# A change to a kernel

A Trainium2 kernel in raw Bass. Each change is traced through the code before it is run; then its result is given, and at the end why.

## The inputs

From the reference program:

~~~python
D_MODEL = 1024
BATCH = 1
SEQ = 512
DEPTH = 2
HEAD_DIM = 64
RET_HEADS = 8
DIL_HEADS = 8
SB_HEADS = D_MODEL // HEAD_DIM
RET_WIDTH = RET_HEADS * HEAD_DIM
DIL_WIDTH = DIL_HEADS * HEAD_DIM
SB_WIDTH = SB_HEADS * HEAD_DIM
HYB_IN = 4 * RET_WIDTH + 3 * DIL_WIDTH
D_FF = 2816
BLOCK = 128
RET_CHUNK = 128
RET_ROPE_THETA = 10000.0
ROPE_THETA = 500000.0
ROPE_DIM = HEAD_DIM // 4
DILATED_PATTERNS = ((128, 1), (512, 4), (2048, 16))
NORM_EPS = 1e-6
GN_EPS = 1e-5
N_EVEN = (DEPTH + 1) // 2
N_ODD = DEPTH // 2
MIX_WIDTH = D_MODEL
POOL_WIDTH = D_MODEL // 2
POOL_WINDOWS = (2, 4, 8, 16)
POOL_GROUPS = len(POOL_WINDOWS)
POOL_GC = POOL_WIDTH // POOL_GROUPS
NSA_HEADS = (MIX_WIDTH - POOL_WIDTH) // HEAD_DIM
KV_GROUPS = 2
HEADS_PER_GROUP = NSA_HEADS // KV_GROUPS
N_BRANCH = 3
CMP_LEN = 32
CMP_STRIDE = 16
SEL_LEN = 64
SEL_TOPN = 16
WINDOW = 512
Q_BLOCK = 128
D_FF_2 = 4 * D_MODEL
ROPE_THETA_2 = 10000.0
EPS = 1e-6
NEG = -1e30
FORCED_SCORE = 1e4
def setup_inputs(seed=0):
    out = dict(first_inputs(seed))
    for name, value in second_inputs(seed + 1).items():
        if name != "x":
            out[name + "_2"] = value
    return out
def setup_inputs(seed=0):
    import zlib
    import numpy as np
    out = dict(_drawn_inputs(seed))
    spreads = {}
    factors = {'ffn1_norm': 3.903,
     'ffn2_norm': 5.185,
     'ret_gn': 6.666,
     'final_norm': 2.67,
     'b_mod_2': 2.736,
     'norm1_2': 6.794,
     'q_norm_2': 8.0,
     'k_norm_2': 8.0}
    for name, (base, spread) in spreads.items():
        noise = np.random.default_rng([zlib.crc32(name.encode()), seed]).standard_normal(out[name].shape)
        drawn = base * np.exp(spread * noise) if base else spread * noise
        out[name] = __import__('jax').numpy.asarray(drawn.astype(out[name].dtype))
    for name, factor in factors.items():
        out[name] = (out[name] * factor).astype(out[name].dtype)
    return out
~~~

## The kernel

This version passes the check below. Parts that the changes do not touch are left out, as marked.

~~~python
from contextlib import ExitStack
import numpy as np
import concourse.bass as bass
from concourse import mybir
P = 128
SEQ = 512
D = 1024
KC = D // P
TB = SEQ // P
HD = 64
DEPTH = 2
D_FF = 2816
D_FF_2 = 4096
RET_W = 512
SLAB = 2048
FF_CHUNKS = D_FF // P
FF2_HALF = D_FF_2 // P // 2
N_CMP, CMP_LEN, CMP_STRIDE = 31, 32, 16
# ... lines 19 to 27 left out
CONST_COLS = {}
PARAM_COLS = {}
def layout(table, items):
    at = 0
# ... lines 32 to 35 left out
N_CONST = layout(CONST_COLS, [
    ("ones", P), ("bones", P), ("ident", P), ("rot", P), ("rot_dil", P), ("neg_tri", P), ("neg_one", P),
    ("strict", P), ("cos", SEQ), ("sin", SEQ), ("cos_dil", SEQ), ("sin_dil", SEQ),
    ("mask_causal", SEQ), ("mask_dil", SEQ), ("cos_cmp", 32), ("sin_cmp", 32), ("mask_cmp", TB * 32),
# ... lines 40 to 42 left out
N_PARAM = layout(PARAM_COLS, [
    ("norms", len(NORMS) * KC), ("col_d", 1), ("ret_gn", 4), ("c", KC), ("b_mod", DEPTH * 48), ("pool_scale", DEPTH * 4),
    ("q_norm", DEPTH), ("k_norm", DEPTH * 3), ("pe", DEPTH * 2 * CMP_LEN),
])
class Cursor:
    def __init__(self):
        self.slab = 0
        self.proj = 0
# ... lines 51 to 65 left out
        self.ret = 0
        self.retg = 0
        self.att = 0
        self.attg = 0
        self.yt = 0
# ... lines 71 to 77 stand in the diff
    if pairs < 2:
        for i in range(lo, hi):
            step(i, i)
        return
    with eng.Fori(0, pairs) as t:
# ... lines 83 to 86 left out
def hybrid_stack_kernel(nc, A, out, stop=None):
    def slab_cols(w, c0, c1):
        return ("cols", w, c0, c1)
    phases = []
# ... lines 91 to 97 left out
    for l in range(L):
        ffn(3 * l, wslice("ffn1_w_in", l), wslice("ffn1_w_out", l))
        phases.append(("norm", 3 * l + 1, None))
        if l % 2 == 0:
# ... lines 102 to 105 left out
            phases.append(("projT", w, [0, 256, 512], 8, None))
            turn(0, 1, of=of)
            phases.append(("projT", w, [768], 14, None))
            turn(2, 3, of=of)
            phases.append(("projT", w, [1536], 16, None))
# ... lines 111 to 116 left out
            for i in range(3):
                phases.append(("projT", w, [2048 + 256 * i], 8 + 2 * i, None))
                phases.append(("group_norm", i))
            phases.append(("projT", w, [2816], 14, None))
            phases.append(("group_norm", 3))
            turn(0, 1, of=of)
            phases.append(("projV", w, [3072], 0))
            turn(2, 3, 4, of=of)
            phases.append(("projV", w, [3328], 1))
# ... lines 126 to 128 left out
        else:
            w = A["sb_w_in"][0]
            for half in range(2):
                o = 512 * half
                phases.append(("projT", w, [o, o + 256, 1024 + o, 1280 + o], 8, HD ** -0.5))
                phases.append(("projV", w, [2048 + o, 2304 + o], 0))
# ... lines 135 to 138 left out
    for l in range(L):
# ... lines 140 to 142 left out
        phases.append(("projT", w, [1024, 1280], 16, None))
        phases.append(("nsa_pre", l, 0))
        phases.append(("projG", w, [1792], l))
        phases.append(("nsa_pre", l, 1))
        phases.append(("projT", w, [512], 12, None))
# ... lines 148 to 160 stand in the diff
            phases.append(("proj", "relu2", [("row", wslice("w_ff1_2", l), half * FF2_HALF * P)] * (FF2_HALF // 2)))
            phases.append(("outp", wslice("w_ff2_2", l), half * FF2_HALF, FF2_HALF // 2, ("mod", l, 5), "act"))
    if stop is not None:
# ... lines 164 to 170 stand in the diff
        place = [16512]
        def sb(name, shape, dt=F32, at=None):
            words = int(np.prod(shape[1:]))
            offset = place[0] if at is None else at
            t = nc.alloc_sbuf_tensor_at(name, shape, dt, offset=offset)
            if at is None:
# ... lines 177 to 182 left out
        w_hi = sb("w_hi", [P, 2, SLAB], F32R)
        w_lo = sb("w_lo", [P, 2, SLAB], F32R)
        h_hi = sb("h_hi", [P, KC, SEQ], F32R)
        h_lo = sb("h_lo", [P, KC, SEQ], F32R)
# ... lines 187 to 201 left out
        gates = sb("gates", [P, TB, 24])
# ... lines 203 to 216 left out
        ps = ctx.enter_context(nc.psum_tensor("ps", [P, 8, SEQ], F32))
        mod_rows = nc.dram_tensor("mod_rows", (DEPTH * 6, D), F32, kind="Internal").ap()
        def C(name, lo=0, n=None):
            at, width = CONST_COLS[name]
            return consts[:, at + lo:at + (width if n is None else lo + n)]
        def PR(name, i, n=1):
            at, _ = PARAM_COLS[name]
# ... lines 224 to 243 left out
        def load_slab(sp, i, e, fill):
            if not isinstance(i, int) or i >= 2:
                sp.wait_ge(s["w_lo_done"], i - 1)
            for dst, src in fill(raw[:, e % 2]):
                sp.dma_start(dst, src).then_inc(w_loaded[e % 2], 16)
        def split_hi(eng, i, e):
            eng.wait_ge(w_loaded[e % 2], i * 16 + (32 - 16 * (e % 2)))
            if not isinstance(i, int) or i >= 2:
                eng.wait_ge(s["slab_used"], i - 1)
            eng.copy(w_hi[:, e % 2], raw[:, e % 2]).then_inc(s["w_hi_done"], 1)
        def split_lo(eng, i, e):
            eng.wait_ge(s["w_hi_done"], i + 1)
            eng.tensor_tensor(w_lo[:, e % 2], raw[:, e % 2], w_hi[:, e % 2].bitcast(F32),
                              ALU.subtract).then_inc(s["w_lo_done"], 1)
# ... lines 258 to 267 left out
        THREE = ((0, 0), (0, 1), (1, 0))
        def proj_piece_T(pe, e, bank, piece, inc, ks=range(KC), before=None, after=None):
            wbuf, hbuf = (w_hi, w_lo), (h_hi, h_lo)
            for i, k in enumerate(ks):
                if before:
                    before(i)
                for n, (a, b) in enumerate(THREE):
                    at = k * 256 + piece * P
                    mm = pe.matmul(ps[:, bank], wbuf[a][:, e % 2, at:at + P], hbuf[b][:, k],
# ... lines 277 to 279 left out
            if inc:
                mm.then_inc(s["slab_used"], 1)
        def keep_warm(pe, bank, n=1):
            for _ in range(n):
                pe.matmul(ps[:, bank], h_hi[:, 0, 0:P], h_hi[:, 0], start=True, stop=True)
        def keep_warm_by_weights(pe, c, n):
            pe.wait_ge(s["w_lo_done"], c.slab + 1)
            for _ in range(n):
                pe.matmul(ps[:, 2], w_hi[:, c.slab % 2, 0:P], w_hi[:, c.slab % 2, 0:SEQ], start=True, stop=True)
        def pe_stats(pe, c, i):
            n = c.norm - 1
            pe.wait_ge(s["sq_done"], KC * n + i + 1)
            for b in range(TB):
                mm = pe.matmul(ps[:, 0, b:b + 1], nbuf[:, i % 2, b * P:(b + 1) * P], PR("col_d", 0),
                               start=(i == 0 and b == 0), stop=(i == KC - 1 and b == TB - 1), skip_group_check=True)
            mm.then_inc(s["ssq_done"], 1)
        def pe_bcast(pe, c):
# ... lines 297 to 299 left out
            for b in range(TB):
                mm = pe.matmul(ps[:, 1, b * P:(b + 1) * P], rcol[:, b:b + 1].to_broadcast([P, P]), C("ident"),
                               start=True, stop=True)
            mm.then_inc(s["bcast_done"], 1)
        def pe_first_proj(pe, c):
            pe.wait_ge(s["w_lo_done"], c.slab + 1)
            bank = 4 + 2 * (c.proj % 2)
            stats = (lambda i: pe_stats(pe, c, i)) if c.deferred else None
            proj_piece_T(pe, c.slab, bank, 0, False, c.order,
                         lambda i: pe.wait_ge(s["h_lo_done"], KC * (c.hnorms - 1) + i + 1), stats)
            proj_piece_T(pe, c.slab, bank + 1, 1, True)
            if c.deferred:
                pe_bcast(pe, c)
            c.fresh = False
# ... lines 314 to 319 stand in the diff
            elif c.outs:
                pe.wait_ge(s["x_ready"], KC * c.outs)
            s0, q0 = c.slab, c.proj
            def step(j, e):
                pe.wait_ge(s["w_lo_done"], j + (s0 + 1))
                if not isinstance(j, int) or q0 + j >= 2:
                    pe.wait_ge(s["evac_act"], j + (q0 - 1))
                    pe.wait_ge(s["evac_dve"], j + (q0 - 1))
                bank = 4 + 2 * ((q0 + e) % 2)
                if kind == "G":
                    wbuf, hbuf = (w_hi, w_lo), (h_hi, h_lo)
                    for k in range(KC):
                        for m, (a, b) in enumerate(THREE):
                            mm = pe.matmul(ps[0:24, bank], wbuf[a][:, (s0 + e) % 2, k * 256:k * 256 + 24], hbuf[b][:, k],
                                           start=(k == 0 and m == 0), stop=(k == KC - 1 and m == 2))
                    mm.then_inc(s["slab_used"], 1)
                    return
                if kind == "T":
                    proj_piece_T(pe, s0 + e, bank, 0, False)
                    proj_piece_T(pe, s0 + e, bank + 1, 1, True)
                    return
                width = 256
                wbuf, hbuf = (w_hi, w_lo), (h_hi, h_lo)
                for t in range(TB):
                    o = ps[:, bank + t // 2, (t % 2) * 256:(t % 2) * 256 + width]
                    for k in range(KC):
                        for m, (a, b) in enumerate(THREE):
                            mm = pe.matmul(o, hbuf[b][:, k, t * P:(t + 1) * P],
                                           wbuf[a][:, (s0 + e) % 2, k * 256:k * 256 + width],
                                           start=(k == 0 and m == 0), stop=(k == KC - 1 and m == 2))
                mm.then_inc(s["slab_used"], 1)
            lo = 0
            if q0 < 2:
                for j in range(2 - q0):
                    step(j, j)
                lo = 2 - q0
# ... lines 356 to 361 stand in the diff
            def products(e, half, d, first, final):
                for m, (a, b) in enumerate(THREE):
                    at = half * D + d * P
                    mm = pe.matmul(ps[:, d], wbuf[a][:, (s0 + e) % 2, at:at + P],
                                   abuf[b][:, (r0 + e) % 2, half * SEQ:(half + 1) * SEQ],
                                   start=(first and m == 0), stop=(final and m == 2))
                return mm
            def begin(j):
                pe.wait_ge(s["w_lo_done"], j + (s0 + 1))
# ... lines 371 to 376 left out
            pe.wait_ge(s["evac_act"], c.proj - 1)
            pe.wait_ge(s["evac_dve"], c.proj - 1)
            for d in early:
                products(0, 0, d, True, False)
            pe.wait_ge(s["evac_act"], c.proj)
            pe.wait_ge(s["evac_dve"], c.proj)
            for d in (last_banks, last_banks + 1):
                products(0, 0, d, True, False)
            for d in range(KC):
                mm = products(0, 1, d, False, False)
            mm.then_inc(s["slab_used"], 1)
            def step(j, e):
                begin(j)
                for half in range(2):
                    for d in range(KC):
                        mm = products(e, half, d, False, False)
                mm.then_inc(s["slab_used"], 1)
            first_then_pairs(pe, 1, n - 1, step)
            begin(n - 1)
            for d in update_order(c):
                products(n - 1, 0, d, False, False)
                mm = products(n - 1, 1, d, False, True)
                mm.then_inc(s["slab_used" if d == update_order(c)[-1] else "bank_done"], 1)
# ... lines 400 to 403 left out
        def beside_proj(eng, c, n, last, step_work, split, a_split=None):
# ... lines 405 to 416 left out
        def a_split_hi(eng, c, j, e, ahead=0):
            if not isinstance(j, int) or j >= 2:
                eng.wait_ge(s["slab_used"], j + (c.slab - 1))
            src = act[:, bass.ds(j * 2, 2), :] if not isinstance(j, int) else act[:, 2 * j:2 * j + 2, :]
            if ahead:
                eng.wait_ge(s["evac_dve"], c.proj + 4)
            eng.copy(a_hi[:, (c.outp + e) % 2].rearrange("p (a t) -> p a t", a=2), src).then_inc(s["a_hi_done"], 1)
        def a_split_lo(eng, c, j, e, ahead=0):
# ... lines 425 to 430 left out
        def beside_outp(eng, c, n, last, split, a_split, begun):
# ... lines 432 to 436 left out
            def step(j, e, more, ahead):
                eng.wait_ge(s["slab_used"], j + (s0 + 1))
# ... lines 439 to 449 left out
        def pe_rope(pe, c, xs, rot):
            for i, (x, o) in enumerate(xs):
# ... lines 452 to 454 left out
                pe.matmul(o, C(rot), x, start=True, stop=True).then_inc(s["rope_rot"], 1)
            c.rope += len(xs)
        def dve_rope(eng, c, xs, cos, sin, tmp):
            for i, (x, o) in enumerate(xs):
                n, width = c.rope + i, x.shape[-1]
                xc, xs_ = tmp[:, n % 2, 0:width], tmp[:, 2 + n % 2, 0:width]
                eng.tensor_tensor(xc, x, C(cos, 0, width), ALU.mult).then_inc(s["rope_cos"], 1)
                eng.wait_ge(s["rope_rot"], n + 1)
                eng.tensor_tensor(xs_, o, C(sin, 0, width), ALU.mult).then_inc(s["rope_sin"], 1)
# ... lines 464 to 469 left out
        def pe_hn_sum(pe, c, sqs, col):
            c.hnsq += len(sqs)
            pe.wait_ge(s["hn_sq"], c.hnsq)
            for j, x in enumerate(sqs):
                for b, m in hn_width(x):
                    at = col + 8 * j + 2 * b
                    mm = pe.matmul(ps[0:m, 3, at:at + 2], x[:, b * P:b * P + m], C("head_cols"), start=True, stop=True)
            mm.then_inc(s["hn_sum"], 1)
# ... lines 478 to 481 left out
        def dve_hn_factor(eng, c, m, w, col, upto=None, eps=EPS):
# ... lines 483 to 493 left out
        def pe_hn_bcast(pe, c, x, o, r, j):
            for b, m in hn_width(x):
                at = 8 * j + 2 * b
                mm = pe.matmul(o[:, b * P:b * P + m], r[0:m, at:at + 2].rearrange("p h d -> p (h d)"),
                               C("ident")[0:m, 0:m], start=True, stop=True)
            mm.then_inc(s["hn_bcast"], 1)
# ... lines 500 to 513 left out
        def pe_attention(pe, c, spec):
# ... lines 515 to 521 left out
            for i in range(n + 9):
# ... lines 523 to 530 left out
                if 2 <= i <= n + 1:
                    g, h = jobs[i - 2]
                    I = spec["groups"][g][0]
# ... lines 534 to 538 left out
                    for b in range(I + 1):
                        tr = pe.transpose(ps[:, 2 + a % 2, b * P:(b + 1) * P], p_buf(spec, a)[:, b * P:(b + 1) * P],
                                          C("ident"))
                    tr.then_inc(s["att_t"], 1)
                if 3 <= i <= n + 2:
# ... lines 544 to 549 left out
                    for b in range(I + 1):
                        mm = pe.matmul(ps[:, 4 + ag % 2, h * HD:(h + 1) * HD], scr[:, 4 + a % 2, b * P:(b + 1) * P],
                                       spec["v"](br, h, b), start=(b == 0), stop=(b == I))
                    mm.then_inc(s["att_o"], 1)
                if i in y_at:
# ... lines 555 to 558 left out
                    for d in range(4):
                        tr = pe.transpose(ps[:, 6, d * P:(d + 1) * P], scr[:, 6 + y_at[i], d * P:(d + 1) * P],
                                          C("ident"))
                    tr.then_inc(s["yt_t"], 1)
# ... lines 563 to 566 left out
        def act_attention(eng, c, spec):
# ... lines 568 to 571 left out
            for i in range(n + 9):
                if i < n:
                    g, h = jobs[i]
                    W = (spec["groups"][g][0] + 1) * P
# ... lines 576 to 584 left out
                if 2 <= i <= n + 1:
                    g, h = jobs[i - 2]
                    W = (spec["groups"][g][0] + 1) * P
# ... lines 588 to 592 left out
                if i in y_at:
                    I = y_at[i]
# ... lines 595 to 601 left out
        def dve_attention(eng, c, spec):
            jobs = att_jobs(spec)
            n = len(jobs)
            for i in range(n + 4):
                if i < n:
                    g, h = jobs[i]
                    I = spec["groups"][g][0]
                    W = (I + 1) * P
# ... lines 610 to 623 left out
        def dve_group(eng, c, spec, g):
            I, br, first, last = spec["groups"][g]
# ... lines 626 to 633 left out
            dst = y if first else scr[:, 10]
# ... lines 635 to 644 left out
        def link(eng, ins, also=None):
# ... lines 646 to 652 left out
        def _(sp):
            c = Cursor()
            sp.dma_start(params[:, :], A["params"]).then_inc(s["in_loaded"], 16)
            def rows(w):
                return w.rearrange("(k p) n -> p k n", p=P)
            def load(n, fill):
                s0 = c.slab
                lo = min(max(0, 2 - s0), n)
                for j in range(lo):
                    load_slab(sp, s0 + j, s0 + j, lambda dst: fill(dst, j))
                    if s0 + j == 0:
                        sp.dma_start(xT[:, :, :], A["xT"]).then_inc(s["in_loaded"], 16)
                    elif s0 + j == 1:
                        sp.dma_start(consts[:, :], A["consts"]).then_inc(s["consts_loaded"], 16)
                first_then_pairs(sp, lo, n, lambda j, e: load_slab(sp, j + s0, s0 + e, lambda dst: fill(dst, j)))
                c.slab += n
            decays_asked = False
            for pi, ph in enumerate(phases):
                if ph[0] == "proj":
                    kind, w, off = ph[2][0]
                    def fill(dst, j):
                        d3 = dst.rearrange("p (k n) -> p k n", n=256)
                        if kind == "pair":
                            return [(d3[:, :, a * P:(a + 1) * P], rows(w)[:, :, bass.ds(j * P + a * off, P)])
                                    for a in range(2)]
                        return [(d3[:, a * 4:a * 4 + 4, :], rows(w)[:, a * 4:a * 4 + 4, bass.ds(j * 256 + off, 256)])
                                for a in range(2)]
                    load(len(ph[2]), fill)
                elif ph[0] == "outp":
                    w, c0, n = ph[1:4]
                    def fill(dst, j):
                        wr = w.rearrange("(k p) n -> k p n", p=P)
                        return [(dst[:, a * D:(a + 1) * D],
                                 wr[bass.ds(j * 2 + (c0 + a), 1), :, :].rearrange("k p n -> p (k n)"))
                                for a in range(2)]
                    load(n, fill)
                elif ph[0] in ("projT", "projV"):
                    for col in ph[2]:
                        def fill(dst, j):
                            d3 = dst.rearrange("p (k n) -> p k n", n=256)
# ... lines 693 to 698 stand in the diff
                        return [(d3[:, a * 4:a * 4 + 4, 0:24], rows(ph[1])[:, a * 4:a * 4 + 4, 1792:1816])
                                for a in range(2)]
                    load(1, fill)
                elif ph[0] == "rope" and not decays_asked:
                    decays_asked = True
                    sp.wait_ge(s["x_ready"], KC * sum(q[0] == "outp" for q in phases[:pi]))
                    sp.dma_start(scr[:, 0:8], A["decays"].rearrange("h p t -> p h t")).then_inc(s["dec_loaded"], 16)
                elif ph[0] == "nsa_pre" and ph[2] == 0:
                    l = ph[1]
                    before = phases[:pi]
                    sp.wait_ge(s["x_ready"], KC * sum(q[0] == "outp" or q[2:] == ("final",) for q in before))
                    for g in range(2):
                        rows_g = slice(g * HD, g * HD + HD)
                        sp.dma_start(scr[rows_g, 4:12].rearrange("p a t -> p (a t)").rearrange("p (b l o) -> p b l o", b=2, l=CMP_LEN),
                                     A["cmp_w1_2"][l].rearrange("b (l d) o -> d b l o", d=HD)).then_inc(s["cm_w"], 16)
                        sp.dma_start(w2[rows_g], A["cmp_w2_2"][l].rearrange("b d o -> d b o")).then_inc(s["cm_w"], 16)
                    sp.wait_ge(s["h_lo_done"], KC * sum(q[0] == "norm" and q[2] != "final" for q in before))
                    sp.dma_start(pool_w, A["pool_w_2"][l].rearrange("g c d -> c g d")).then_inc(s["cm_w"], 16)
            sp.wait_ge(s["x_ready"], KC * sum(ph[0] == "outp" or ph[2:] == ("final",) for ph in phases))
# ... lines 718 to 722 left out
        nsa_v = act[:, 20:22].rearrange("p a t -> p (a t)").rearrange("p (b n) -> p b n", b=TB)
        dil_spec = {
            "groups": [(I, 0, True, True) for I in range(TB)], "q": Q0, "y": 4, "mask": "mask_dil", "gate": None,
            "spare": act[:, 20],
            "k": lambda br, h: act[qk_rows(h), K0 + h // 2],
            "v": lambda br, h, b: head_v[:, b, h * HD:(h + 1) * HD],
# ... lines 729 to 739 left out
        gates_T = act[0:24, 7]
# ... lines 741 to 747 left out
        def sb_packed(kind, h, J):
            at = (2 * kind + h % 2) * (2 * SEQ + 2 * P) + sb_at[J]
# ... lines 750 to 778 left out
        def beside_projection(eng, c, ph, last, split, mine, name, next_ph=None):
            for i in range(len(ph[2])):
                eng.wait_ge(s["slab_used"], c.slab + 1)
                bank = 4 + 2 * (c.proj % 2)
                if mine == 0 or i < len(ph[2]) - 1 or next_ph not in STEPS:
                    split(eng, c.slab + 2, c.slab)
                else:
                    c.late_split = lambda n=c.slab: split(eng, n + 2, n)
                if ph[0] == "projG":
                    if mine == 0:
                        eng.copy(gates_T, ps[0:24, bank]).then_inc(s[name], 1)
                    else:
                        eng.wait_ge(s[name], c.proj)
                        eng.sem_inc(s[name], 1)
                elif not c.deferred:
                    dst, src = evac_projection(ph, i, bank, mine)
                    (eng.copy if mine == 0 else eng.tensor_copy)(dst, src).then_inc(s[name], 1)
                elif ph[0] == "projT" and mine == 1:
                    eng.wait_ge(s["rstd_done"], c.norm)
                    for piece in range(2):
                        dst, src = evac_projection(ph, i, bank, piece)
                        scale = ph[4] if ph[4] is not None and i < 2 else 1.0
                        ins = eng.scalar_tensor_tensor(dst, src, scale, rstd[:, :], ALU.mult, ALU.mult)
                    ins.then_inc(s[name], 1)
                elif ph[0] == "projV" and mine == 0:
                    eng.wait_ge(s["rstd_done"], c.norm)
                    for b in range(TB):
                        dst, src = evac_projection(ph, i, bank, b // 2)
                        ins = eng.mul(dst[:, b % 2], src[:, b % 2], rcol[:, b:b + 1])
                    ins.then_inc(s[name], 1)
                else:
                    if c.proj:
                        eng.wait_ge(s[name], c.proj)
                    eng.sem_inc(s[name], 1)
                c.slab += 1
                c.proj += 1
        def wait_projections(eng, c):
            eng.wait_ge(s["evac_act"], c.proj)
            eng.wait_ge(s["evac_dve"], c.proj)
        @block.tensor
        def _(pe):
            c = Cursor()
            pe.wait_ge(s["in_loaded"], 32)
            for ph in phases:
# ... lines 823 to 831 left out
                        pe_bcast(pe, c)
                        keep_warm_by_weights(pe, c, 6)
                    if ph[2] == "final":
                        c.outs += 1
                        c.order = range(KC)
# ... lines 837 to 843 stand in the diff
                    pe_proj(pe, c, 1, "G")
                elif ph[0] == "outp":
                    pe_outp(pe, c, ph[3])
                elif ph[0] == "rope":
                    pe.wait_ge(s["evac_dve"], c.proj - 1)
                    pe_rope(pe, c, rope_xs(c, ph[1]), ph[2])
                elif ph[0] == "retention":
                    wait_projections(pe, c)
                    pe.wait_ge(s["rope_done"], c.rope)
                    for i in range(33):
                        if i < 32:
# ... lines 855 to 857 left out
                            keep_warm(pe, 2 + i % 2, 1)
# ... lines 859 to 861 left out
                        if i:
# ... lines 863 to 866 left out
                            pe.matmul(ps[qk_rows(h), (h // 2) % 2, J * P:], ret_v[:, J, h * HD:(h + 1) * HD],
                                      scr[:, 8 + (i - 1) % 2, 0:SEQ - J * P], start=(J == 0), stop=(J == 3)
                                      ).then_inc(s["ret_o"], 1)
                elif ph[0] == "group_norm":
                    step = ph[1]
                    if step == 0:
                        pe.wait_ge(s["ret_copy"], 4)
                        for g in (0, 1):
                            pe.matmul(ps[:, g], C("bones"), act[:, g], start=True, stop=True).then_inc(s["ret_mean"], 1)
                    elif step == 1:
                        pe_hn_sum(pe, c, [nbuf[:, 0], nbuf[:, 1]], 0)
                        pe.wait_ge(s["ret_cen"], 2)
                        for g in (2, 3):
                            pe.matmul(ps[:, g - 2], C("bones"), act[:, g], start=True, stop=True).then_inc(s["ret_mean"], 1)
# ... lines 881 to 896 left out
                elif ph[0] == "stick":
# ... lines 898 to 905 left out
                    def sb_a(h, J):
                        b = b0 + 4 * h + 3 - J
                        W = SEQ - J * P
# ... lines 909 to 911 left out
                        mm = pe.matmul(o[:, 0:W], C("neg_tri"), sp_of(J), start=False, stop=(J == 3),
                                       skip_group_check=True)
                        if J < 3:
                            if J < 2:
                                pe.wait_ge(s["sb_sum"], 2 * (h0 + h) + 2 - J)
                            mm = pe.matmul(o[:, P:W], C("neg_one"), sp_of(3) if J == 2 else sb_tail(J),
                                           start=False, stop=True, skip_group_check=True)
                        mm.then_inc(s["sb_a"], 1)
                    def sb_o(h):
# ... lines 921 to 924 left out
                        for J in range(TB):
                            mm = pe.matmul(ps[qk_rows(h), 4 + pair % 2, J * P:], head_v[:, J, h * HD:(h + 1) * HD],
                                           sb_w(h0 + h, J), start=(J == 0), stop=(J == 3))
                        mm.then_inc(s["sb_o"], 1)
# ... lines 929 to 936 left out
                                sb_o(h - 1)
                    sb_o(7)
                    c.sb += 32
                    c.sbh += 8
# ... lines 941 to 946 stand in the diff
                    pe.wait_ge(s["v_bd"], 8 * (l + 1))
                    for I in range(TB):
                        for h in range(8):
                            straight = h % 2 == h // 4
                            at = I * P + (h // 2) * 32
# ... lines 952 to 958 stand in the diff
                        for g in range(2):
                            at = (I % 2) * 256 + g * P
                            tr = pe.transpose(ps[:, 2 + I // 2, at:at + P],
# ... lines 962 to 967 stand in the diff
                        for g in range(2):
                            at = (I % 2) * 256 + g * P
                            mm = pe.matmul(ps[:, 4 + I, g * 256:(g + 1) * 256], scr[:, 4 + I // 2, at:at + P],
                                           v_cmp[:, g], start=True, stop=True)
                        mm.then_inc(s["cb_mix"], 1)
                    pe.wait_ge(s["cb_o"], TB * l + 1)
                    keep_warm(pe, 4, 5)
                    pe.wait_ge(s["cb_o"], TB * (l + 1))
# ... lines 976 to 983 left out
                elif ph[0] == "nsa_pre":
                    l, step = ph[1:]
                    if step == 1:
                        pe_hn_sum(pe, c, [nbuf[:, 0], nbuf[:, 1]], 0)
# ... lines 988 to 1007 stand in the diff
                        for i in range(2):
                            pe_hn_bcast(pe, c, act[:, 17 + i], ps[:, i], hn_r, i)
                        pe.wait_ge(s["cm_act"], 2 * (l + 1))
                        for g in range(2):
                            r = slice(g * HD, g * HD + HD)
                            pe.matmul(ps[r, 2, 64:64 + N_CMP], w2[r, 0], hid[r, 0, 0:N_CMP], start=True, stop=True)
                            mm = pe.matmul(cmp_values(g), hid[r, 1, 0:N_CMP], w2[r, 1], start=True, stop=True)
                        mm.then_inc(s["cm_o"], 1)
# ... lines 1016 to 1039 left out
        def _(eng):
# ... lines 1041 to 1046 left out
            for pi, ph in enumerate(phases):
                last = pi == last_slabs
                if ph[0] == "norm":
                    n = c.norm
                    c.deferred = ph[2] is None
                    for i, k in enumerate(c.order):
                        if c.outs:
                            eng.wait_ge(s["x_ready"], KC * (c.outs - 1) + i + 1)
                        if c.deferred:
                            eng.mul(h_hi[:, k], xT[:, k], PR("norms", ph[1] * KC + k)).then_inc(s["h_hi_done"], 1)
# ... lines 1057 to 1068 left out
                    if ph[2] not in (None, "final"):
                        for i, k in enumerate(c.order):
                            eng.wait_ge(s["h_full"], KC * (c.hnorms - 6) + i + 1)
                            at = ph[2][0] * 48 + ph[2][1] * KC + k
# ... lines 1073 to 1079 left out
                elif ph[0] == "proj":
                    def work(j, e, bank, split):
                        q = c.proj + e
                        eng.wait_ge(s["slab_used"], j + (c.slab + 1))
                        if split:
                            split()
                        if ph[1] == "swiglu":
                            eng.wait_ge(s["gate_normed"], j + (c.proj - c.relus + 1))
                            eng.activation(stage[:, q % 2, 0:SEQ], stage[:, q % 2, 0:SEQ], ACT.Silu
                                           ).then_inc(s["evac_act"], 1)
                        else:
                            eng.wait_ge(s["evac_dve"], j + (c.proj - 1))
                            eng.activation(stage[:, q % 2].rearrange("p (a t) -> p a t", a=2), ps[:, bank:bank + 2],
                                           ACT.Relu).then_inc(s["evac_act"], 1)
# ... lines 1094 to 1165 left out
                elif ph[0] == "nsa":
                    l = ph[1]
                    wait_projections(eng, c)
                    for half in range(2):
# ... lines 1170 to 1175 stand in the diff
                    eng.wait_ge(s["cb_o"], TB * (l + 1))
                    act_attention(eng, c, nsa_spec)
                    for g in range(4):
                        eng.wait_ge(s["pl_mm"], 4 * l + g + 1)
                        eng.mul(act[:, g], ps[:, g], PR("pool_scale", 4 * l + g)).then_inc(s["pl_y"], 1)
                    eng.wait_ge(s["yt_y"], c.yt)
                    eng.wait_ge(s["pl_y"], 4 * l + 4)
                elif ph[0] == "nsa_pre":
                    l, step = ph[1:]
                    def squares(chunk):
                        eng.wait_ge(s["evac_act"], c.proj)
                        eng.wait_ge(s["evac_dve"], c.proj)
# ... lines 1188 to 1191 left out
                    elif step == 1:
                        act_hn_root(eng, c, P, 16)
                        eng.wait_ge(s["cm_h"], 2 * (l + 1))
                        for kv in range(2):
                            eng.activation(hid[:, kv, 0:N_CMP], ps[:, 2, 32 * kv:32 * kv + N_CMP], ACT.Silu
                                           ).then_inc(s["cm_act"], 1)
                        eng.wait_ge(s["gate_t"], l + 1)
                        eng.activation(gates[:, :, :], ps[:, 1, 0:TB * 24].rearrange("p (b n) -> p b n", b=TB), ACT.Sigmoid).then_inc(s["gate_sig"], 1)
# ... lines 1200 to 1216 left out
                    elif step == 6:
                        eng.wait_ge(s["rope_done"], 16 + 7 * (l + 1))
                        for g in range(2):
                            eng.copy(k_cmp[(1 - g) * HD:(2 - g) * HD, 1, 0:N_CMP],
                                     k_cmp[g * HD:(g + 1) * HD, 0, 0:N_CMP]).then_inc(s["kd_copy"], 1)
        @block.gpsimd
        def _(eng):
# ... lines 1224 to 1226 left out
            for g in range(DEPTH * 6):
# ... lines 1228 to 1253 left out
                if part == 5:
                    eng.wait_ge(s["mod_col"], 16 * (g + 1))
                    of_l = slice(l * 48, l * 48 + 48)
# ... lines 1257 to 1266 left out
            eng.wait_ge(s["consts_loaded"], 16)
            sums = [m_in[:, 0, 0:SEQ], m_in[:, 1, 0:SEQ]]
            n_sum = n_tail = 0
            for pi, ph in enumerate(phases):
# ... lines 1271 to 1277 stand in the diff
                    u = act[:, 8 + g]
                    cur, span = u, 1
                    for a in range(g + 1):
                        nxt = sums[a % 2]
                        eng.tensor_copy(nxt[:, 0:span], cur[:, 0:span]).then_inc(s["pl_sum"], 1)
# ... lines 1283 to 1288 left out
                    eng.tensor_tensor(mean[:, 0:16], cur[:, 0:16], C("pool_head", 16 * g, 16), ALU.mult
# ... lines 1290 to 1293 left out
                    eng.tensor_tensor(u, mean, u, ALU.subtract).then_inc(s["pl_x"], 1)
                    eng.wait_ge(s["pl_x"], 4 * l + g + 1)
        @block.vector
        def _(eng):
            c = Cursor()
            split_lo(eng, 0, 0)
            eng.wait_ge(s["in_loaded"], 32)
            c.pending_split = lambda: split_lo(eng, 1, 1)
            for pi, ph in enumerate(phases):
                last = pi == last_slabs
                if ph[0] == "norm":
                    n = c.norm
                    c.deferred = ph[2] is None
                    if c.deferred:
                        def low(i, k):
                            eng.wait_ge(s["h_hi_done"], KC * c.hnorms + i + 1)
                            eng.scalar_tensor_tensor(h_lo[:, k], xT[:, k], PR("norms", ph[1] * KC + k),
# ... lines 1311 to 1343 left out
                    elif not c.deferred:
# ... lines 1345 to 1354 left out
                        def low(i):
                            k = c.order[i]
                            at = l * 48 + part * KC + k
# ... lines 1358 to 1368 left out
                elif ph[0] == "proj":
                    def work(j, e, bank, split):
                        q = c.proj + e
                        st = stage[:, q % 2]
                        if ph[1] == "swiglu":
                            eng.wait_ge(s["slab_used"], j + (c.slab + 1))
                            eng.tensor_tensor(st[:, 0:SEQ], ps[:, bank], rstd[:, :], ALU.mult).then_inc(s["gate_normed"], 1)
                            eng.tensor_tensor(st[:, SEQ:], ps[:, bank + 1], rstd[:, :], ALU.mult).then_inc(s["up_normed"], 1)
# ... lines 1377 to 1379 left out
                            eng.wait_ge(s["evac_act"], j + (c.proj + 1))
                            dst = act[:, bass.ds(j, 1), :].rearrange("p a t -> p (a t)")
                            eng.tensor_tensor(dst, st[:, 0:SEQ], st[:, SEQ:], ALU.mult).then_inc(s["evac_dve"], 1)
                        else:
                            if split:
                                split()
                            eng.wait_ge(s["evac_act"], j + (c.proj + 1))
                            dst = act[:, bass.ds(j * 2, 2), :]
                            st = st.rearrange("p (a t) -> p a t", a=2)
                            eng.tensor_tensor(dst, st, st, ALU.mult).then_inc(s["evac_dve"], 1)
# ... lines 1390 to 1396 left out
                elif ph[0] == "outp":
# ... lines 1398 to 1402 left out
                    def update(i, ph=ph, order=c.order, base=base, slabs=c.slab):
# ... lines 1404 to 1406 left out
                        else:
                            at = ph[4][1] * 48 + ph[4][2] * KC + d
# ... lines 1409 to 1411 left out
                        else:
                            eng.wait_ge(s["slab_used"], slabs)
# ... lines 1414 to 1426 left out
                elif ph[0] == "rope":
                    eng.wait_ge(s["evac_dve"], c.proj)
                    dve_rope(eng, c, rope_xs(c, ph[1]), ph[3], ph[4], rope_tmp)
                elif ph[0] == "retention":
# ... lines 1431 to 1435 left out
                    for i in range(32):
                        h, J = i // 4, i % 4
                        W = SEQ - J * P
# ... lines 1439 to 1476 left out
                elif ph[0] == "stick":
                    wait_projections(eng, c)
                    b0, h0 = c.sb, c.sbh
                    def sb_cut(i):
# ... lines 1481 to 1483 left out
                        eng.tensor_tensor(w, w, C("strict"), ALU.min).then_inc(s["sb_cut"], 1)
# ... lines 1485 to 1495 left out
                    for i in range(32):
                        b, h, J = b0 + i, i // 4, 3 - i % 4
                        W = SEQ - J * P
# ... lines 1499 to 1505 left out
                        eng.tensor_tensor(o[:, 0:P], o[:, 0:P], C("strict"), ALU.mult).then_inc(s["sb_msk"], 1)
# ... lines 1507 to 1522 left out
                elif ph[0] == "nsa":
# ... lines 1524 to 1526 left out
                    def blocks(v):
                        return v.rearrange("p (i h) -> p i h", i=TB)
                    eng.wait_ge(s["cb_s"], l + 1)
                    mask = C("mask_cmp").rearrange("p (i n) -> p i n", i=TB)[:, :, 0:N_CMP].unsqueeze(2)
                    for odd in range(2):
                        link(eng, eng.tensor_tensor(
                            p_cmp[:, :, :, 0:N_CMP].rearrange("p i (a b) n -> p i a b n", b=2)[:, :, :, odd],
                            ps[:, odd].rearrange("p (i a n) -> p i a n", i=TB, a=4)[:, :, :, 0:N_CMP],
                            mask.to_broadcast([P, TB, 4, N_CMP]), ALU.add), "cb_sm")
                    pc = p_cmp[:, :, :, 0:N_CMP]
                    link(eng, eng.tensor_reduce(blocks(mx), pc, AX, ALU.max))
                    link(eng, eng.tensor_scalar(mx, mx, -1e20, None, ALU.max))
                    for half in range(2):
# ... lines 1540 to 1545 stand in the diff
                    link(eng, eng.reciprocal(den, den))
                    link(eng, eng.tensor_tensor(blocks(den), blocks(den),
                                                gates[:, :, :].rearrange("p i (h b) -> p i h b", b=3)[:, :, :, 0], ALU.mult))
                    for I in range(TB):
                        eng.wait_ge(s["cb_mix"], TB * l + I + 1)
                        link(eng, eng.tensor_tensor(scr[:, 6 + I].rearrange("p (h d) -> p h d", h=8),
                                                    ps[:, 4 + I].rearrange("p (h d) -> p h d", h=8),
                                                    blocks(den)[:, I].unsqueeze(2).to_broadcast([P, 8, HD]),
                                                    ALU.mult), "cb_o")
                    dve_attention(eng, c, nsa_spec)
                elif ph[0] == "nsa_pre":
                    l, step = ph[1:]
                    tmp = scr[:, 4:8]
                    if step == 0:
                        wait_projections(eng, c)
                        for kv in range(2):
                            src = act[:, 16 + 3 * kv].rearrange("p (n j) -> p j n", j=CMP_STRIDE)
                            for a in range(2):
                                pe_ = PR("pe", (2 * l + kv) * CMP_LEN + a * CMP_STRIDE, CMP_STRIDE)
                                ins = eng.tensor_tensor(windows(kv)[:, a * CMP_STRIDE:(a + 1) * CMP_STRIDE],
# ... lines 1566 to 1602 left out
def constants():
    t = np.zeros((P, N_CONST), np.float32)
    def put(name, value):
        at, width = CONST_COLS[name]
# ... lines 1607 to 1700 left out
~~~

## The check

Each version is built for the chip and then run in the instruction-level simulator with its race detector on. The run must end, and the outputs must be finite and agree with the reference within bounds. A version can fail by a data race, a semaphore race, a deadlock, NaN or inf, wrong values, a read of memory that it has not written, or a refusal by the build. The simulator fills memory that was never written with NaN and refuses most reads of bytes that still belong to an earlier tile. The race detector takes semaphore waits and drains, with what follows from them, as order. Queue order serves between TensorE's matmuls and transposes, except in the row-tile case below; on another engine it does not order a compute instruction's write after an earlier compute instruction's read, whatever the distance. It also counts as data races, when nothing orders them, two engines on one PSUM bank and 32-partition quadrant, reads included; two matmuls from different row tiles of one tiling mode into one bank and quadrant; and two Pool instructions in which different Q7 cores both read or both write the same 16 partitions, the cores being counted from each operand's start partition. A wait on an engine's compute instruction covers its earlier compute instructions. Most reads of SBUF or PSUM bytes last written under another tensor's name are refused, padding included.

## Change 1, to the kernel above

~~~diff
--- before.py
+++ after.py
@@ -71,7 +71,7 @@
         self.sb = 0
         self.sbh = 0
         self.pool = 0
-        self.cmp = 0
+        self.begun = 0
         self.cmpb = 0
 def first_then_pairs(eng, lo, hi, step):
     pairs = (hi - lo) // 2
@@ -148,13 +148,12 @@
         phases.append(("nsa_pre", l, 2))
         phases.append(("projT", w, [768], 14, None))
         phases.append(("nsa_pre", l, 3))
+        phases.append(("projV", w, [1536], 0))
+        phases.append(("nsa_pre", l, 4))
         phases.append(("projT", w, [0], 8, None))
-        phases.append(("nsa_pre", l, 4))
-        phases.append(("projT", w, [256], 10, None))
         phases.append(("nsa_pre", l, 5))
-        phases.append(("projV", w, [1536], 0))
         phases.append(("nsa_pre", l, 6))
-        phases.append(("nsa", l))
+        phases.append(("nsa", l, [256], ("projT", w, [256], 10, None)))
         phases.append(("outp", wslice("w_out_2", l), 0, KC // 2, ("mod", l, 2), "mix"))
         phases.append(("norm", 8 + 2 * l, (l, 3)))
         for half in range(2):
@@ -164,7 +163,7 @@
         phases = phases[:stop]
     def slabs_of(ph):
         return {"proj": lambda: len(ph[2]), "outp": lambda: ph[3], "projT": lambda: len(ph[2]),
-                "projV": lambda: len(ph[2]), "projG": lambda: 1}.get(ph[0], lambda: 0)()
+                "projV": lambda: len(ph[2]), "projG": lambda: 1, "nsa": lambda: 1}.get(ph[0], lambda: 0)()
     N_SLABS = sum(slabs_of(ph) for ph in phases)
     last_slabs = max(i for i, ph in enumerate(phases) if slabs_of(ph))
     with ExitStack() as ctx:
@@ -314,6 +313,8 @@
             c.slab += 1
             c.proj += 1
         def pe_proj(pe, c, n, kind):
+            if n == 0:
+                return
             if c.fresh:
                 pe_first_proj(pe, c)
                 n -= 1
@@ -356,6 +357,27 @@
             first_then_pairs(pe, lo, n, step)
             c.slab += n
             c.proj += n
+        def dense_T(pe, c, n):
+            for _ in range(n):
+                pe.wait_ge(s["w_lo_done"], c.slab + 1)
+                pe.wait_ge(s["evac_act"], c.proj - 1)
+                pe.wait_ge(s["evac_dve"], c.proj - 1)
+                bank = 4 + 2 * (c.proj % 2)
+                wbuf, hbuf = (w_hi, w_lo), (h_hi, h_lo)
+                for piece in range(2):
+                    for k in range(KC):
+                        at = k * 256 + piece * P
+                        for m, (a, b) in enumerate(THREE):
+                            mm = pe.matmul(ps[:, bank + piece], wbuf[a][:, c.slab % 2, at:at + P], hbuf[b][:, k],
+                                           start=(k == 0 and m == 0), stop=(k == KC - 1 and m == 2))
+                            if piece == 1 and k == KC - 1 and m == 2:
+                                mm.then_inc(s["slab_used"], 1)
+                                c.slab += 1
+                                c.proj += 1
+                            yield
+        def advance(fill, n):
+            for _ in range(n):
+                next(fill, None)
         def pe_outp(pe, c, n):
             s0, r0 = c.slab, c.outp
             wbuf, abuf = (w_hi, w_lo), (a_hi, a_lo)
@@ -693,6 +715,13 @@
                             return [(d3[:, a * 4:a * 4 + 4, :], rows(ph[1])[:, a * 4:a * 4 + 4, col:col + 256])
                                     for a in range(2)]
                         load(1, fill)
+                elif ph[0] == "nsa":
+                    col = ph[2][0]
+                    def fill(dst, j):
+                        d3 = dst.rearrange("p (k n) -> p k n", n=256)
+                        return [(d3[:, a * 4:a * 4 + 4, :], rows(ph[3][1])[:, a * 4:a * 4 + 4, col:col + 256])
+                                for a in range(2)]
+                    load(1, fill)
                 elif ph[0] == "projG":
                     def fill(dst, j):
                         d3 = dst.rearrange("p (k n) -> p k n", n=256)
@@ -837,7 +866,8 @@
                 elif ph[0] == "proj":
                     pe_proj(pe, c, len(ph[2]), "T")
                 elif ph[0] == "projT":
-                    pe_proj(pe, c, len(ph[2]), "T")
+                    pe_proj(pe, c, len(ph[2]) - c.begun, "T")
+                    c.begun = 0
                 elif ph[0] == "projV":
                     pe_proj(pe, c, len(ph[2]), "V")
                 elif ph[0] == "projG":
@@ -941,6 +971,8 @@
                     pe.wait_ge(s["sb_y"], c.sbh // 2)
                 elif ph[0] == "nsa":
                     l = ph[1]
+                    fill = dense_T(pe, c, 1)
+                    advance(fill, 24)
                     wait_projections(pe, c)
                     pe.wait_ge(s["kd_copy"], 6 * (l + 1))
                     pe.wait_ge(s["rope_done"], c.rope)
@@ -952,7 +984,7 @@
                             mm = pe.matmul(ps[:, h % 2, at:at + N_CMP], act[qk_rows(h), 12 + h // 2, I * P:(I + 1) * P],
                                            k_cmp[qk_rows(h), 0 if straight else 1, 0:N_CMP], start=True, stop=True)
                     mm.then_inc(s["cb_s"], 1)
-                    keep_warm(pe, 7, 10)
+                    advance(fill, 24)
                     for I in range(TB):
                         if I % 2 == 0:
                             pe.wait_ge(s["cb_exp"], 2 * l + I // 2 + 1)
@@ -962,6 +994,7 @@
                                               p_cmp[:, I, 4 * g:4 * g + 4].rearrange("p h n -> p (h n)"), C("ident"))
                         if I % 2:
                             tr.then_inc(s["cb_t"], 1)
+                    wait_projections(pe, c)
                     for I in range(TB):
                         if I % 2 == 0:
                             pe.wait_ge(s["cb_pt"], 2 * l + I // 2 + 1)
@@ -988,20 +1021,24 @@
                         pe.wait_ge(s["cm_w"], 80 * (l + 1))
                         pe.wait_ge(s["cm_kp"], 2 * (l + 1))
                         w1 = scr[:, 4:12].rearrange("p a t -> p (a t)").rearrange("p (b l o) -> p b l o", b=2, l=CMP_LEN)
+                        gate_proj = c.proj
+                        fill = dense_T(pe, c, 1)
+                        c.begun = 1
                         for kv in range(2):
-                            for g in range(2):
-                                r = slice(g * HD, g * HD + HD)
-                                for j in range(CMP_LEN):
-                                    if j % 8 == 0:
-                                        keep_warm(pe, 0)
+                            for j in range(CMP_LEN):
+                                if j % 8 == 0:
+                                    advance(fill, 6)
+                                if kv == 0 and j == 16:
+                                    pe.wait_ge(s["evac_act"], gate_proj)
+                                    for b in range(TB):
+                                        tr = pe.transpose(ps[:, 1, b * 24:(b + 1) * 24], gates_T[:, b * P:(b + 1) * P],
+                                                          C("ident")[0:24, 0:24])
+                                    tr.then_inc(s["gate_t"], 1)
+                                for g in range(2):
+                                    r = slice(g * HD, g * HD + HD)
                                     mm = pe.matmul(ps[r, 2, 32 * kv:32 * kv + N_CMP], w1[r, kv, j], windows(kv)[r, j],
                                                    start=(j == 0), stop=(j == CMP_LEN - 1))
                             mm.then_inc(s["cm_h"], 1)
-                        pe.wait_ge(s["evac_act"], c.proj)
-                        for b in range(TB):
-                            tr = pe.transpose(ps[:, 1, b * 24:(b + 1) * 24], gates_T[:, b * P:(b + 1) * P],
-                                              C("ident")[0:24, 0:24])
-                        tr.then_inc(s["gate_t"], 1)
                     elif step == 2:
                         pe.wait_ge(s["hn_chain"], 2 + 4 * l + 1)
                         pe.wait_ge(s["gate_sig"], l + 1)
@@ -1170,6 +1207,7 @@
                         eng.wait_ge(s["cb_sub"], 2 * l + half + 1)
                         p = p_cmp[:, 2 * half:2 * half + 2, :, 0:N_CMP]
                         eng.activation(p, p, ACT.Exp, scale=HD ** -0.5).then_inc(s["cb_exp"], 1)
+                    beside_projection(eng, c, ph[3], last, split_hi, 0, "evac_act")
                     for half in range(2):
                         eng.wait_ge(s["cb_t"], 2 * l + half + 1)
                         eng.copy(scr[:, 4 + half], ps[:, 2 + half]).then_inc(s["cb_pt"], 1)
@@ -1271,7 +1309,7 @@
                 if ph[0] != "nsa":
                     continue
                 l = ph[1]
-                n_proj = sum(slabs_of(q) for q in phases[:pi] if q[0] in ("proj", "projT", "projV", "projG")) - 1
+                n_proj = sum(slabs_of(q) for q in phases[:pi] if q[0] in ("proj", "projT", "projV", "projG", "nsa")) + 1
                 eng.wait_ge(s["evac_act"], n_proj)
                 eng.wait_ge(s["evac_dve"], n_proj)
                 for g, win in enumerate(POOL_WINDOWS):
@@ -1540,6 +1578,7 @@
                         h2 = slice(2 * half, 2 * half + 2)
                         eng.tensor_tensor(pc[:, h2], pc[:, h2], blocks(mx)[:, h2].unsqueeze(3).to_broadcast([P, 2, 8, N_CMP]),
                                           ALU.subtract).then_inc(s["cb_sub"], 1)
+                    beside_projection(eng, c, ph[3], last, split_lo, 1, "evac_dve")
                     eng.wait_ge(s["cb_exp"], 2 * (l + 1))
                     link(eng, eng.tensor_reduce(blocks(den), pc, AX, ALU.add))
                     link(eng, eng.tensor_scalar(den, den, 1e-30, None, ALU.max))
~~~

### Trace

1. The diff, hunk by hunk.
- `Cursor`: `cmp` becomes `begun`.
- Phase list: `projV [1536]` moves before `nsa_pre 4`, `projT [0]` before `nsa_pre 5`. `projT [256]` goes inside the `nsa` tuple.
- `slabs_of`: `nsa` counts one slab.
- `pe_proj`: returns on n == 0.
- New `dense_T` and `advance`: a generator of matmuls into banks 4 to 7, with `slab_used`.
- SP: an `nsa` load, raw slab, column 256.
- PE `projT`: subtracts `c.begun`.
- PE `nsa`: 24 + 24 dense matmuls, `keep_warm(pe, 7, 10)` removed, a second `wait_projections`.
- PE `nsa_pre 1`: dense work between compression matmuls (bank 2), gate transposes (bank 1) moved up, g loop made innermost.
- ACT and DVE `nsa`: one `beside_projection` each.
- Pool: `n_proj` constant.

2. Does the generator finish? Two pieces, eight k and three products give 48 yields. The cursor lines run before the 48th yield. In `nsa_pre 1`, `j % 8 == 0` holds at j = 0, 8, 16, 24 for both kv, so 8 × 6 = 48. In `nsa`, 24 + 24 = 48. Each time `slab_used` rises once and `c.slab`, `c.proj` once. The following `projT [512]` calls `pe_proj` with 1 - 1 = 0, returns, and `c.begun = 0`. Counts close.

3. Are the operands those of the ordinary projection? `at = k * 256 + piece * P`, `hbuf[b][:, k]`, start at k = 0, m = 0 and stop at k = 7, m = 2 match `proj_piece_T`. Bank `4 + 2 * (c.proj % 2)` matches the consumer's `bank`. Both pieces finish before the cursor moves, so the bank does not shift midway.

4. Is the bank free when dense work starts? With c.proj = Q, the pair was last used by projection Q-2. The waits `evac_act >= Q - 1` and `evac_dve >= Q - 1` cover it. In `nsa_pre 1` the gate projection is Q-1, in the other pair, so its pending copy does not meet the dense writes.

5. Can `w_lo_done` deadlock in `nsa_pre 1`? Call the gate slab G; the dense slab is G+1. Its split belongs to the handling of slab G-1, the last of `[1024, 1280]`. If that split is made late, it must run before the gate phase stores another `c.late_split`. The line that runs it is left out. Its load on SP waits `w_lo_done >= G`, the split of slab G-1, and does not depend on compression. From PE, ACT and DVE need only `slab_used` of earlier slabs. No cycle appears.

6. Gate transposes. `gate_proj = c.proj` is taken before the generator can raise the cursor, and `evac_act >= gate_proj` covers the copy into `gates_T`. ACT makes that copy before `nsa_pre 1`, where it waits for `cm_h`, so PE waiting inside the compression loop closes no cycle. Bank 1 is read by ACT after `gate_t`; bank 2 holds the open compression sums, and the transpose does not touch it.

7. Do the interleaved g groups destroy each other? g = 0 writes partitions 0 to 63, g = 1 writes 64 to 127, both in bank 2. The Trainium skill's PSUM page gives the zero region as bank times quadrants written, and calls groups in different quadrants of one bank independent. At j = 0 the g = 1 start clears only quadrants 2 and 3. At kv = 1 the starts clear bits, not the kv = 0 data in columns 0 to 30, which are finished. The two row tiles never share a quadrant. `cm_h` is attached to the g = 1 matmul at j = 31; the TensorE page has matmuls complete in program order, so it covers g = 0.

8. New overlap: `slab_used` for `[512]` now rises at kv = 1, j = 24, before windows 24 to 31 are read. ACT waits `cm_h` twice over before reaching the evacuation. DVE may copy into `act[:, 13]` sooner. Is that where `windows(1)` lies? The placement of `windows` and the DVE lines of step 1 are left out, so no fault follows from the printed lines. Weight buffers are safe: `split_hi` waits for `slab_used` of the slab it replaces, and `split_lo` waits for `w_hi_done`.

9. The reordering. Chunks 8 to 11 are the pool inputs (`u = act[:, 8 + g]`), and chunks 12 to 15 feed the scores. The scores in `nsa` read `act[..., 12 + h // 2, ...]`, unaffected by column 256. Values from `[1536]` arrive earlier and their evacuation is covered by the first `wait_projections` in `nsa`. Whether steps 4 and 5 use the value chunks as scratch is left out; their one visible temporary is `scr[:, 4:8]`. Step 6 shows only `k_cmp` copies on ACT.

10. `nsa` on PE. The first `advance(fill, 24)` fills one bank of the pair; then `wait_projections` waits for Q, all already issued. Scores go to banks 0 and 1, `cb_s` is raised, and the second 24 matmuls follow. Transposes use banks 2 and 3. The mix writes `ps[:, 4 + I]`, banks 4 to 7, which would collide with ACT and DVE evacuation. The second `wait_projections` sees c.proj = Q + 1 and orders both copies first. That closes the collision and the overwrite.

11. Progress in `nsa`. DVE does `cb_sub` twice, then waits `slab_used`. ACT does both exponentials, then the same. PE raises `slab_used` without waiting for `cb_exp`. For slab X, ACT's `split_hi(X+2)` needs the SP load, which waits `w_lo_done >= X + 1`, slab X's own split, already consumed by PE. DVE's `split_lo(X+2)` needs `w_hi_done >= X + 3`, from ACT. ACT then waits `cb_t`, which PE raises from the exponentials. The chain runs out with no cycle.

12. Evacuation in `nsa`. The preceding norm carries a tuple, so `c.deferred` is false and the plain copies run: ACT piece 0, DVE piece 1, in different banks, with `ph[3]` having destination base 10. `next_ph` defaults to None, so DVE splits at once unless None is in `STEPS`, which is left out but tested as a set of phase kinds. ACT always splits at once. `outp` then begins at slab X+1, with X+2 already split, as after any projection.

13. SP and counts. The load reads `rows(ph[3][1])` with `col` 256, two DMAs as `w_loaded` expects. It lies between `projT [0]` and `outp`, which is PE's order. `q[2:] == ("final",)` is false for the longer `nsa` tuple. The slab total is unchanged: one `projT` removed, one `nsa` added.

14. Pool. For layer l, the sum over earlier phases, with `"nsa"` included so layer 1 counts layer 0's, equals Q; +1 gives Q + 1, exactly after columns 256 to 511 land in chunks 10 and 11. The former -1 skipped the trailing value projection, so the constants agree. Pool gates neither evacuation; PE's pool matmuls come later.

15. Weighing. No fault follows from the printed lines. The riskiest new access is the dense use of banks 4 to 7 just before the mix, closed by the second `wait_projections(pe, c)`. What remains open is the unseen placement of `windows` and of the scratch in steps 4 to 6. A pass is forecast.

Verdict before the run: it passes the check (chance of passing: 80 in 100).

### Result

The version passed the check. It also gave the right result on a Trainium2 chip.

## Why change 1 passed

A near version failed with a data race:

~~~text
RaceCondition: Single-core race (core 0)
WRITE(act_55) without proper synchronization with prior op READ(act_55) which is Pool instruction #396, but this WRITE is only synchronized with Pool instructions through #383.
Prior Instruction I-16118 :  PL TensorCopy wait:S[pl_x]>=6 out=[dt.float32@m_in_61_set:[[2048, 128], [1, 1]]] in=[dt.float32@act_55_set+5120:[[11264, 128], [1, 1]]]  update:S[pl_sum]++1
Current Instruction I-14700 : ACT TensorCopy out=[dt.float32@act_55_set+5120:[[11264, 128], [1, 512]]] in=[dt.float32@ps_set+3072:[[4096, 128], [1, 512]]]  update:S[evac_act]++1
~~~

From that version to this one:

~~~diff
--- before.py
+++ after.py
@@ -1310,5 +1310,5 @@
                     continue
                 l = ph[1]
-                n_proj = sum(slabs_of(q) for q in phases[:pi] if q[0] in ("proj", "projT", "projV", "projG")) + 1
+                n_proj = sum(slabs_of(q) for q in phases[:pi] if q[0] in ("proj", "projT", "projV", "projG", "nsa")) + 1
                 eng.wait_ge(s["evac_act"], n_proj)
                 eng.wait_ge(s["evac_dve"], n_proj)
~~~

The easiest place to break is the Pool wait before pooling. Columns 256 to 511 are now projected inside `nsa`, and `beside_projection` copies them to chunks 10 and 11, which Pool reads as `u = act[:, 8 + g]`. Pool must therefore wait for one evacuation more than all those before this phase. The passing line counts `"nsa"` among the earlier phases and adds 1. For layer 0 no earlier `nsa` exists. For layer 1 the count includes layer 0's inner projection.

The near version left out `"nsa"`, so its layer 1 wait fell one short and could be met before the inner projection was copied. The message fits: `pl_x>=6` is 4·1 + 1 + 1, the wait after group 1 of layer 1. The Pool TensorCopy that follows reads `act` at element 5120, which is 10·512, chunk 10. The ACT copy writes the same chunk from PSUM element 3072, bank 6, and nothing orders the two. The deciding rule comes from the check and the message: only waits and drains, with what follows from them, order such a pair.

The PSUM side is held by the second `wait_projections(pe, c)`, before the mix writes banks 4 to 7.

The trace in hindsight. The forecast was right. Step 14 decided it: it counted layer 0's `nsa` for layer 1 and arrived at Q + 1, the count the near version misses. The closing step ranked the mix banks as riskiest instead, and step 10 closes those.

Step 8 is false in "ACT waits `cm_h` twice over": the code has one wait, for the count `2 * (l + 1)`.

Step 12's "The preceding norm carries a tuple" rests on left-out lines. Steps 5, 8 and 9 left the late split, the placement of `windows` and the scratch of steps 4 to 6 open; the pass settles these for the simulator's check, and the chip run gave the right result.

To carry over. When a projection moves inside a phase that another engine's cumulative wait counts around, recompute that wait for each layer, including the inner projections of earlier layers.
